# A change to a kernel

A Trainium2 kernel in raw Bass. Each change is traced through the code before it is run; then its result is given, and at the end why.

## The inputs

From the reference program:

~~~python
D_MODEL = 1024
BATCH = 1
SEQ = 512
DEPTH = 1
CHUNK = 64
N_PREV_CHUNKS = 8
BAND_CHUNKS = N_PREV_CHUNKS + 1
N_HEADS = 16
HEAD_DIM = 64
D_ATTN = N_HEADS * HEAD_DIM
D_CONV = D_MODEL
CONV_WIDTH = 3
MAX_REL = 256
D_FF = 4 * D_MODEL
N_BRANCHES = 2
EPS = 1e-6
NEG_INF = -1e30
DEPTH_2 = 2
F32 = jnp.float32
N_MIXERS = 4
GRID_W = 64
MEM_LEN = 256
NORM_EPS = 1e-6
ATT_HEADS = 16
ATT_KV_HEADS = 4
ATT_HEAD_DIM = D_MODEL // ATT_HEADS
ATT_Q_W = ATT_HEADS * ATT_HEAD_DIM
ATT_KV_W = ATT_KV_HEADS * ATT_HEAD_DIM
ROPE_THETA = 10000.0
WINDOW = 128
ATT_BLOCK = 128
NA_ROWS_MAX = 8
NA_COLS = 16
NA_QCOLS = 16
NA_KCOLS = NA_QCOLS + NA_COLS
X_HEADS = 4
X_HEAD_DIM = 128
X_W = X_HEADS * X_HEAD_DIM
HG_KEY_DIM = 128
HG_HEADS = D_MODEL // HG_KEY_DIM
HG_VAL_DIM = D_MODEL // HG_HEADS
HG_W = HG_HEADS * HG_KEY_DIM
HG_CHUNK = 16
SSM_INNER = 2 * D_MODEL
SSM_HEAD_DIM = 64
SSM_HEADS = SSM_INNER // SSM_HEAD_DIM
SSM_GROUPS = 8
SSM_HEADS_PER_GROUP = SSM_HEADS // SSM_GROUPS
def setup_inputs(seed=0):
    out = dict(first_inputs(seed))
    for name, value in second_inputs(seed + 1).items():
        if name != "x":
            out[name + "_2"] = value
    return out
def setup_inputs(seed=0):
    import zlib
    import numpy as np
    out = dict(_drawn_inputs(seed))
    spreads = {}
    factors = {'q_norm_g': 8.0,
     'k_norm_g': 8.0,
     'conv_b': 4.901,
     'b_gate': 8.0,
     'mem_norm_g_2': 4.602,
     'a_sink_2': 8.0,
     'b_lb_logits_2': 60.632,
     'ffn_conv_b_2': 4.283,
     'b_norm_g_2': 8.0}
    for name, (base, spread) in spreads.items():
        noise = np.random.default_rng([zlib.crc32(name.encode()), seed]).standard_normal(out[name].shape)
        drawn = base * np.exp(spread * noise) if base else spread * noise
        out[name] = jnp.asarray(drawn.astype(out[name].dtype))
    for name, factor in factors.items():
        out[name] = (out[name] * factor).astype(out[name].dtype)
    return out
~~~

## The kernel

This version passes the check below. Parts that the changes do not touch are left out, as marked.

~~~python
import itertools
from contextlib import ExitStack
import numpy as np
import concourse.bass as bass
from concourse import mybir
F32 = mybir.dt.float32
F32R = mybir.dt.float32r
ALU = mybir.AluOpType
ACT = mybir.ActivationFunctionType
P = 128
T = 512
D = 1024
DT = D // P
BLOCKS = T // P
# ... lines 15 to 19 left out
BANKS = 4
# ... lines 21 to 26 left out
MEM = 256
KV_HEADS = 4
X_HEADS = 4
FF2 = 2816 // P
HG_HEADS, HG_CHUNK = 8, 16
CHUNKS = T // HG_CHUNK
BLOCK_CHUNKS = P // HG_CHUNK
# ... lines 34 to 66 left out
        self.name, self.cbs, self.kt = name, cbs, kt
# ... lines 68 to 79 left out
class Order:
    def __init__(self, eng, own):
        self.eng, self.own, self.count, self.last = eng, own, {}, None
    def wait(self):
        if self.last is not None:
            self.eng.wait_ge(*self.last)
    def __call__(self, ins, sem=None):
        sem = self.own if sem is None else sem
        ins.then_inc(sem, 1)
        self.count[sem] = self.count.get(sem, 0) + 1
        self.last = (sem, self.count[sem])
# ... lines 91 to 95 left out
        self.first, self.tiles, self.second = first, tiles, second
# ... lines 97 to 100 left out
    def __init__(self, q, k, width, bias, scale, sink, v, out_part, out_cols, last, dst, heads_bias=None):
        self.q, self.k, self.width, self.bias, self.scale, self.sink = q, k, width, bias, scale, sink
        self.v, self.out_part, self.out_cols, self.last, self.dst = v, out_part, out_cols, last, dst
        self.heads_bias = heads_bias
def build(nc, stream, x_in, mem_in, consts_in, rope_in, params_in, masks_in, ext_in, out):
    stages = {}
    slot = cb = 0
    prev = None
    for name, cbs, kt in STAGES:
# ... lines 110 to 115 left out
    with ExitStack() as ctx:
        def sem(name):
            return ctx.enter_context(nc.semaphore(name))
        KB = 1024
# ... lines 120 to 126 left out
        h_hi = sb("h_hi", [DT, T], 64 * KB, F32R)
        h_lo = sb("h_lo", [DT, T], 80 * KB, F32R)
# ... lines 129 to 134 left out
        small = {}
# ... lines 136 to 144 left out
        ffn_tmp = sb("ffn_tmp", [2, T], at)
# ... lines 146 to 150 left out
        def ar(name, shape, kb, dtype=F32):
            return sb(name, shape, arena + int(kb * KB), dtype)
        square = ar("square", [2, T], 70)
        rms = ar("rms", [T], 74)
        rstd = ar("rstd", [T], 56)
# ... lines 156 to 175 left out
        o2 = ar("o2", [12, T], 0)
        o_lo2 = ar("o_lo2", [12, T], 0, F32R)
        o_hi2 = ar("o_hi2", [12, T], 24, F32R)
        o_hi3 = Joined(ar("o_hi_x", [X_HEADS, T], 24, F32R), X_HEADS, sb("o_hi_heads", [HG_HEADS, T], 80 * KB, F32R))
# ... lines 180 to 190 left out
        hg_in = [ar(f"hg_in{i}", [5, T], 24 + 10 * i) for i in range(2)]
        hg_v = ar("hg_v", [BLOCKS, P], 44)
# ... lines 193 to 195 left out
        hg_s_f, hg_s_b, hg_ke_f, hg_ke_b = [ar(n, [BLOCKS, P], 62 + 2 * i) for i, n in enumerate(
            ["hg_s_f", "hg_s_b", "hg_ke_f", "hg_ke_b"])]
# ... lines 198 to 204 stand in the diff
        end_f, end_b = ar("end_f", [3 * CHUNKS + 2], 93.5), ar("end_b", [3 * CHUNKS + 2], 95.5)
        def const(name, n=P):
            c = CONST_COLS[name]
            return consts[:, c:c + n]
        def param(name, i=0):
            c = PARAM_COLS[name]
            return params[:, c + i:c + i + 1]
        acc = [ctx.enter_context(nc.psum_tensor(f"acc{i}", [P, T], F32)) for i in range(BANKS)]
        ps_s = [ctx.enter_context(nc.psum_tensor(f"ps_s{i}", [P, T], F32)) for i in range(2)]
        ps_t = ctx.enter_context(nc.psum_tensor("ps_t", [P, T], F32))
        ps_o = ctx.enter_context(nc.psum_tensor("ps_o", [P, T], F32))
# ... lines 216 to 240 left out
        sq_ready = sem("sq_ready")
        sq_used = sem("sq_used")
# ... lines 243 to 257 left out
        pn_ready = sem("pn_ready")
        pt_made = sem("pt_made")
# ... lines 260 to 265 stand in the diff
        rope_ready = sem("rope_ready")
        gelu_ready = sem("gelu_ready")
# ... lines 268 to 273 left out
        hg_exp = sem("hg_exp")
        hg_rest = sem("hg_rest")
# ... lines 276 to 278 left out
        hg_ket = sem("hg_ket")
        hg_s = sem("hg_s")
# ... lines 281 to 286 stand in the diff
        for pair in range(HEADS // 2):
            for t, parity in itertools.product(range(BLOCKS), range(2)):
                h, off = 2 * pair + parity, HEAD_DIM * parity
                cols, last = slice(t * P, (t + 1) * P), parity == 1 and t == BLOCKS - 1
                units1.append(Unit(
# ... lines 292 to 303 left out
        for layer in range(2):
            for h in range(X_HEADS):
                for t in range(BLOCKS):
                    units_x[layer].append(Unit(
                        q=xq[:, h, t * P:(t + 1) * P], k=mem_k[layer][:, h, :], width=MEM, bias=small["zero"][:].to_broadcast([P, MEM]),
                        scale=float(P) ** -0.5, sink=None, v=[mem_v[layer][:, b, h * P:(h + 1) * P] for b in range(MEM // P)],
                        out_part=0, out_cols=(t * P, (t + 1) * P), last=t == BLOCKS - 1,
                        dst=o2[:, h + (0 if layer else DT), :]))
        CONV_TILES = stages["conv"].cbs * DT // len(units1)
        conv_turn = lambda c: ((c + 1) * DT - 1) // CONV_TILES + 1
        XQ_FIRST, XQ_TILES = 13, 3
        xq_turn = lambda c: ((c - XQ_FIRST + 1) * DT - 1) // XQ_TILES + 1
# ... lines 316 to 323 stand in the diff
        HEAD_TILES = [0, 8, 16, 26, 36, 40]
        b_in_turn = lambda j: ((j + 1) * DT - 1) // B_IN_TILES
# ... lines 326 to 346 left out
        def _(pool):
            def split(slot):
# ... lines 349 to 355 left out
                nc.gpsimd.tensor_tensor(lo, raw, f32(hi), ALU.subtract).then_inc(split_made, 1)
            nc.gpsimd.memset(small["zero"][:], 0.0).then_inc(zero_made, 1)
# ... lines 358 to 360 left out
        def lagged(cbs, first, upto):
            plan, nxt = {}, 0
            for c in range(first, cbs + 1):
                n_ = min(upto - nxt, upto if c == cbs else min(2, c - nxt))
                plan[c] = list(range(nxt, nxt + n_))
                nxt += n_
# ... lines 367 to 374 stand in the diff
                t_free[:] = [(sem_, value)]
            def three_passes(st, ps, s, t, x_hi, x_lo, k, cols):
# ... lines 377 to 382 left out
            def bank_free(st, c):
                if c < BANKS:
                    if st.prev is not None:
                        pe.wait_ge(st.prev.free, st.prev.cbs - BANKS + c + 1)
                else:
                    pe.wait_ge(st.free, c - (BANKS - 1))
# ... lines 389 to 413 left out
            def block_tiles(st, first, end, x_hi, x_lo, cols=T):
                for tile in range(first, end):
                    c, k = divmod(tile, st.kt)
                    if k == 0:
                        bank_free(st, c)
                    if tile % SLOT_TILES == 0:
                        pe.wait_ge(split_made, st.first_slot + tile // SLOT_TILES + 1)
                    three_passes(st, acc[st.bank(c)][:, 0:cols], (st.first_slot + tile // SLOT_TILES) % RING,
                                 tile % SLOT_TILES, x_hi, x_lo, k, cols)
# ... lines 423 to 432 left out
            def waits_for(sem_, first):
                return lambda k: pe.wait_ge(sem_, first + k + 1)
            def sum_square(i, tiles, ones, cols=T, sq=square):
                if i == 0:
                    n["rms"] += 1
                    take_t(rms_ready, n["rms"])
                pe.wait_ge(sq_ready, n["sq"] + 1)
                nc.tensor.matmul(ps_t[:, 0:cols], ones, sq[:, n["sq"] % sq.shape[1], 0:cols],
                                 start=(i == 0), stop=(i == tiles - 1)).then_inc(sq_used, 1)
                n["sq"] += 1
# ... lines 443 to 452 left out
            def rotate(st, i):
# ... lines 454 to 456 left out
                nc.tensor.matmul(ps_t[:], const("rot"), src, start=True, stop=True).then_inc(rope_rot, 1)
            def attention(units, p, p_t, also):
                u0 = n["unit"]
                def scores(j):
# ... lines 461 to 463 left out
                    if u0 + 2 * j >= 2:
                        pe.wait_ge(s_used, u0 + 2 * j)
# ... lines 466 to 472 left out
                def turn(i):
                    u = units[i]
                    take_t(pt_ready, u0 + i + 1)
                    pe.wait_ge(pn_ready, u0 + i + 1)
                    src = p[:, (u0 + i) % P_BUFS, :]
                    for b in range(u.width // P):
                        mm = nc.tensor.transpose(ps_t[:, b * P:(b + 1) * P], src[:, b * P:(b + 1) * P], const("ident"))
# ... lines 480 to 487 stand in the diff
                    for b, i in order if rows < P else sorted(order, key=lambda at: at[1]):
                        u = pair[i]
                        mm = nc.tensor.matmul(ps_o[u.out_part:u.out_part + rows, u.out_cols[0]:u.out_cols[1]], u.v[b],
                                              p_t[:, (u0 + 2 * j + i) % 2, b * P:(b + 1) * P],
                                              start=(b == 0), stop=(b == blocks - 1))
# ... lines 493 to 499 stand in the diff
                    scores(j + LOOK)
                    if j:
                        weigh(j - 1)
                    for i in (2 * j, 2 * j + 1):
                        turn(i)
                        for work in also.get(i, []):
# ... lines 506 to 513 left out
            lead(st, h_hi, h_lo, waits_for(h_ready, 0), first_norm)
# ... lines 515 to 535 left out
            looped(stages["out"], 4, h_hi, h_lo, ready=waits_for(m_ready, 0))
            for half in range(2):
                looped(stages[f"up{half}"], 4, h_hi, h_lo, ready=waits_for(h_ready, n["h"]),
# ... lines 539 to 541 left out
            def post_norm():
                n["rms"] += 1
                n["y"] += 1
                take_t(rms_ready, n["rms"])
                pe.wait_ge(y_sq_used, DT * n["y"])
                for b in range(BLOCKS):
# ... lines 548 to 554 stand in the diff
            def conv_mlp(layer):
                looped(stages[f"ffn_in{layer}"], 4, h_hi, h_lo, ready=waits_for(h_ready, n["h"]), then=input_norm)
                n["h"] += DT
                st = stages[f"ffn_out{layer}"]
                for c in range(st.cbs):
# ... lines 560 to 569 left out
            lead(st, h_hi, h_lo, waits_for(h_ready, n["h"]), input_norm)
# ... lines 571 to 579 left out
            mem_st = stages["memkv"]
# ... lines 581 to 586 left out
            also = {i: [] for i in range(len(units_win) + len(units_x[0]))}
            first_xq, end_xq = XQ_FIRST * DT, st.cbs * DT
            for i, a in enumerate(range(first_xq, end_xq, XQ_TILES)):
                also[i].append(lambda a=a: block_tiles(st, a, min(a + XQ_TILES, end_xq), h_hi, h_lo))
            also[MEM_SUMS].append(mem_sums)
            for k in range(DT):
                also[MEM_LEAD[k]].append(lambda k=k: mem_lead(k))
# ... lines 594 to 602 stand in the diff
            also[X_FIRST - 2 * LOOK - 1].append(mem_ready)
            out_st = stages["a_out"]
            def out_lead(k):
                pe.wait_ge(o_ready, DT + k + 1)
                lead_step(out_st, k, o_hi2, o_lo2)
# ... lines 608 to 617 left out
            lead(st, h_hi, h_lo, waits_for(h_ready, n["h"]), input_norm)
            n["h"] += DT
            def head_in(h, j):
                if h < HG_HEADS:
                    first = (X_HEADS + 5 * h) * DT
                    block_tiles(st, first + HEAD_TILES[j], first + HEAD_TILES[j + 1], h_hi, h_lo)
                else:
                    out_lead(2 * j)
                    out_lead(2 * j + 1)
# ... lines 627 to 629 left out
            first = X_HEADS * DT
            block_tiles(st, first, first + B_IN_TILES, h_hi, h_lo)
            pe.wait_ge(st.free, X_HEADS)
# ... lines 633 to 635 left out
            def head_scores(h, part):
                pe.wait_ge(hg_k[min(part, 1)], h + 1)
                qd, key, rest = (hg_qd_f, hg_qd_b), (hg_grow_f, hg_grow_b), hg_in[h % 2][:, 2:4, :]
                def own(d, bank, at):
                    for b in range(BLOCKS):
                        mm = nc.tensor.matmul(bank[:, at + b * P:at + (b + 1) * P], key[d][:, b * P:(b + 1) * P],
                                              qd[d][:, b * P:(b + 1) * P], start=True, stop=True)
                    return mm
                def level(d, i, bank, at):
                    half = HG_CHUNK << i
                    for b in range(BLOCKS):
                        cols = slice(b * P, (b + 1) * P)
                        if i == 0:
                            k_ = rest[:, d, cols]
                            q_ = qd[d][:, cols].rearrange("p (s x t) -> p s x t", x=2, t=half)[:, :, 1 - d, :]
                        else:
                            k_, q_ = hg_level_k[d][:, i - 1, cols], hg_level_q[d][:, i - 1, b * P // 2:(b + 1) * P // 2]
                        mm = nc.tensor.matmul(bank[:, at + b * P // 2:at + (b + 1) * P // 2], k_, q_, start=True, stop=True)
                    return mm
                if part == 0:
                    if h:
                        pe.wait_ge(hg_chain, h)
                    else:
                        pe.wait_ge(s_used, n["unit"])
                    own(0, ps_s[0], 0)
                    level(0, 0, ps_s[1], 0)
                    mm = level(0, 1, ps_s[1], T // 2)
                else:
                    pe.wait_ge(hg_s, 3 * h + part)
                    if part == 1:
                        level(0, 2, ps_s[0], 0)
                        level(1, 2, ps_s[0], T // 2)
                        level(1, 0, ps_s[1], 0)
                        mm = level(1, 1, ps_s[1], T // 2)
                    else:
                        mm = own(1, ps_s[0], 0)
                mm.then_inc(hg_st, 1)
# ... lines 673 to 677 left out
            def head_updates(h, d):
# ... lines 679 to 682 left out
                for b in range(BLOCKS - 1):
                    src = b + d
# ... lines 685 to 693 stand in the diff
                    if b:
                        parts.append((hg_state_f[:, b - 1, :], hg_qb_f[:, cols]))
                    if b < BLOCKS - 1:
                        parts.append((hg_state_b[:, b, :], hg_qb_b[:, cols]))
# ... lines 698 to 702 left out
            for h in range(HG_HEADS):
# ... lines 704 to 706 left out
                head_in(h + 1, 1)
                if h:
                    head_out(h - 1)
# ... lines 710 to 716 stand in the diff
                head_scores(h, 0)
                head_keys(h, 0)
                if h:
                    head_in(h + 1, 3)
                head_scores(h, 1)
                head_keys(h, 1)
                if h:
                    head_in(h + 1, 4)
                head_scores(h, 2)
                head_updates(h, 0)
# ... lines 727 to 739 stand in the diff
                    act.wait_ge(sq_used, n["sq"] - bufs + 1)
                nc.scalar.activation(sq[:, n["sq"] % bufs, 0:cols], src, ACT.Square).then_inc(sq_ready, 1)
                n["sq"] += 1
            def post_norm(st, sq=square):
                for i in range(DT):
                    if i < 2:
                        act.wait_ge(sq_used, n["sq"])
# ... lines 747 to 754 left out
                    nc.scalar.activation(sq[:, i % 2, :], src, ACT.Square).then_inc(y_sq, 1)
                n["y"] += 1
                root(n["y"], 1.0 / D, small["eps_d"][:], BLOCKS, summed=y_sum)
            def root(sums, scale, eps, cols=T, dst=rms, summed=sq_used):
                act.wait_ge(summed, sums)
                if n["rms"]:
                    act.wait_ge(rms_used, n["rms"])
                nc.scalar.activation(dst[:, 0:cols], ps_t[:, 0:cols], ACT.Sqrt, scale=scale, bias=eps).then_inc(rms_ready, 1)
                n["rms"] += 1
            def norm(src, sem_, first, cols=T, sq=square):
                for i in range(DT):
                    act.wait_ge(sem_, first + i + 1)
                    squared(src[:, i, 0:cols], cols, sq)
                root(n["sq"], 1.0 / D, small["eps_d"][:], cols)
            def attention(units, p, p_t, also):
                u0 = n["unit"]
                def exps(i):
# ... lines 772 to 774 left out
                    act.wait_ge(s_used, u0 + i + 1)
                    nc.scalar.activation(p[:, b, 0:u.width], p[:, b, 0:u.width], ACT.Exp, scale=-1.0,
                                         bias=small["neg_max"][:, b:b + 1],
                                         accum_out=small["row_sum"][:, b:b + 1]).then_inc(p_ready, 1)
                    if u.sink is not None:
                        nc.scalar.activation(small["sink_exp"][:, b:b + 1], u.sink[0], ACT.Exp,
                                             bias=small["neg_max"][:, b:b + 1]).then_inc(sink_ready, 1)
# ... lines 782 to 784 left out
                def take(i):
                    u, b = units[i], (u0 + i) % 2
                    act.wait_ge(pt_made, u0 + i + 1)
                    if u0 + i >= 2:
                        act.wait_ge(pv_done, u0 + i // 2 * 2)
                    nc.scalar.activation(p_t[:, b, 0:u.width], ps_t[:, 0:u.width], ACT.Copy).then_inc(pt_ready, 1)
                def load_bias(i):
                    if i >= len(units) or units[i].heads_bias is None or not units[i].heads_bias[1]:
                        return
                    h = units[i].heads_bias[0]
                    if h >= 2:
                        act.wait_ge(s_used, u0 + i - i % 2)
                    act.dma_start(toeplitz[:, h % 2, :], ext_in[h]).then_inc(bias_in[h % 2], 16)
                for i in range(2):
# ... lines 799 to 810 stand in the diff
            for part, (first, end) in enumerate(zip(X_CUTS[:-1], X_CUTS[1:])):
                act.wait_ge(x_loaded[part], 16)
                for i in range(first, end):
                    squared(x_res[:, i, :])
            root(DT, 1.0 / D, small["eps_d"][:])
# ... lines 816 to 823 left out
            nc.scalar.activation(small["lb_exp"][:], small["lb_exp"][:], ACT.Exp).then_inc(setup_act, 1)
            attention(units1, probs, probs_t, {})
            for c in range(2 * DT):
                act.wait_ge(stages["gate"].free, c + 1)
                nc.scalar.activation(gates[:, c, :], gates[:, c, :], ACT.Tanh, scale=0.5,
                                     bias=small["half_gate_b"][:, c:c + 1]).then_inc(gate_ready, 1)
# ... lines 830 to 843 left out
            also = {MEM_INPUT + 1 + i // 2: lambda i=i: mem_squares([i, i + 1]) for i in range(0, DT, 2)}
# ... lines 845 to 854 left out
            def head_act(h, j, func, done):
                if 0 <= h < HG_HEADS:
                    act.wait_ge(st.free, X_HEADS + 5 * h + j + 1)
                    t_ = hg_in[h % 2][:, j, :]
                    nc.scalar.activation(t_, t_, func).then_inc(done, 1)
            def head_in(h):
                for j in (2, 3):
                    head_act(h, j, ACT.Sigmoid, hg_sig)
                head_act(h, 0, ACT.Silu, hg_silu_q)
                head_act(h - 1, 4, ACT.Silu, hg_silu_g)
            def head_square(h):
# ... lines 866 to 872 stand in the diff
                    act.wait_ge(hg_u, 2 * h - 1 + d)
                nc.scalar.activation([hg_ke_f, hg_ke_b][d][:].rearrange("p b n -> p (b n)"), ps_t[:], ACT.Copy).then_inc(hg_ke, 1)
            def head_forget(h):
                if h == HG_HEADS:
                    return
                for d, key in enumerate([hg_key_f, hg_key_b]):
# ... lines 879 to 882 left out
                    nc.scalar.activation(key[:], hg_in[h % 2][:, 2 + d, :], ACT.Identity, scale=small["less_one"][:, i:i + 1],
                                         bias=small["one_less"][:, i:i + 1]).then_inc(hg_key[d], 1)
# ... lines 885 to 887 left out
            for h in range(HG_HEADS):
                for d in range(2):
# ... lines 890 to 892 left out
                    nc.scalar.activation(f_, f_, ACT.Ln, scale=small["one_less"][:, i:i + 1],
                                         bias=small["lower"][:, i:i + 1]).then_inc(hg_ln, 1)
                for d, (qd, grow) in enumerate([(hg_qd_f, hg_grow_f), (hg_qd_b, hg_grow_b)]):
                    act.wait_ge(hg_cum, 2 * h + d + 1)
                    b_ = hg_in[h % 2][:, 2 + d, :]
                    nc.scalar.activation(qd[:], b_, ACT.Exp).then_inc(hg_exp, 1)
                    nc.scalar.activation(grow[:], b_, ACT.Exp, scale=-1.0).then_inc(hg_exp, 1)
                for d, way in enumerate("fb"):
                    act.wait_ge(hg_rest, 2 * h + d + 1)
                    end, near, rest = (end_f, end_b)[d][:, 1:CHUNKS + 1], (near_f, near_b)[d][:], hg_in[h % 2][:, 2 + d, :]
                    nc.scalar.activation(small["decay_" + way][:], end, ACT.Exp)
                    nc.scalar.activation(near, near, ACT.Exp)
                    nc.scalar.activation(rest, rest, ACT.Exp).then_inc(hg_rest_exp, 1)
# ... lines 906 to 908 left out
                nc.scalar.activation(hg_v[:].rearrange("p b n -> p (b n)"), ps_t[:], ACT.Copy).then_inc(v_ready, 1)
# ... lines 910 to 919 left out
            gelus(1)
            post_norm(stages["ffn_out1"], sq=ffn_tmp)
# ... lines 922 to 928 stand in the diff
                    step(nc.vector.tensor_copy(hi, src))
                    step.wait()
                    step(nc.vector.tensor_tensor(lo, src, f32(hi), ALU.subtract), sem_)
                else:
                    step(nc.vector.tensor_scalar(hi, src, gain, None, ALU.mult))
                    step.wait()
                    step(nc.vector.scalar_tensor_tensor(lo, src, gain, f32(hi), ALU.mult, ALU.subtract), sem_)
            def invert_rms(dst, src=rms, cols=T):
                n["rms"] += 1
                dve.wait_ge(rms_ready, n["rms"])
                step.wait()
                step(nc.vector.reciprocal(dst[:, 0:cols], src[:, 0:cols]), rms_used)
# ... lines 941 to 996 left out
            def attention(units, p, also):
                u0 = n["unit"]
                def top(i):
                    u, b = units[i], (u0 + i) % P_BUFS
                    dve.wait_ge(s_ready, u0 + i + 1)
# ... lines 1002 to 1005 left out
                    if u0 + i >= P_BUFS:
                        dve.wait_ge(pt_made, u0 + i - P_BUFS + 1)
# ... lines 1008 to 1010 left out
                def scales(j):
# ... lines 1012 to 1015 left out
                    dve.wait_ge(p_ready, u0 + 2 * j + 2)
                    if units[2 * j].sink is not None:
                        n["sink"] += 2
                        dve.wait_ge(sink_ready, n["sink"])
                        step(nc.vector.tensor_tensor(total, total, small["sink_exp"][:, b:b + 2], ALU.add))
                        step.wait()
                    step(nc.vector.reciprocal(inverse, total))
                    step.wait()
# ... lines 1024 to 1035 stand in the diff
                        top(2 * j + 1)
                step.wait()
# ... lines 1038 to 1040 left out
                for j in range(len(units) // 2):
                    tops(j + LOOK)
# ... lines 1043 to 1054 stand in the diff
            dve.wait_ge(params_loaded, 16)
            for part, (first, end) in enumerate(zip(X_CUTS[:-1], X_CUTS[1:])):
                dve.wait_ge(x_loaded[part], 16)
                layer_input(x_res, lambda i: param("norm1_g", i), tiles=range(first, end))
# ... lines 1059 to 1127 left out
            also = {i: [] for i in range(len(units1) + 1)}
            for c in range(conv_st.cbs):
                also[conv_turn(c)].append(lambda c=c: conv(c))
            attention(units1, probs, also)
            for work in also[len(units1)]:
                work()
            for c in range(2 * DT):
# ... lines 1135 to 1140 stand in the diff
            dve.wait_ge(gate_ready, 2 * DT)
            for i in range(DT):
# ... lines 1143 to 1173 left out
            def conv_mlp(layer, next_gain):
# ... lines 1175 to 1197 left out
                take_y(stages[f"ffn_out{layer}"], ffn_tmp)
                add_norm(lambda i: param("norm_g", 32 * layer + 24 + i), next_gain)
# ... lines 1200 to 1206 stand in the diff
            st = stages["a_in"]
            plan = lagged(XQ_FIRST, BANKS, 10)
            for c in range(XQ_FIRST):
# ... lines 1210 to 1216 left out
                for i in plan.get(c, []):
                    dst = q_win[:, i, :] if i < DT else k_win[:, i - DT, :]
# ... lines 1219 to 1229 left out
            mem_st = stages["memkv"]
# ... lines 1231 to 1240 left out
            also = {i: [] for i in range(len(units_win) + len(units_x[0]))}
            for c in range(XQ_FIRST, st.cbs):
                also[xq_turn(c)].append(lambda c=c: scaled(st, c, xq[:, c - 12, :]))
            also[MEM_INPUT].append(lambda: dve.wait_ge(mem_loaded, 16))
            for i in range(DT):
                also[MEM_INPUT + i // 2].append(lambda i=i: layer_input(mem, lambda i: param("mem_g", i), MEM, [i]))
            also[MEM_SUMS + 1].append(lambda: invert_rms(rstd_in, cols=MEM))
            for c in range(mem_st.cbs):
# ... lines 1249 to 1260 stand in the diff
            st = stages["b_in"]
            for j in range(X_HEADS):
                scaled(st, j, xq[:, j, :])
            def head_in(h, j):
                if h < HG_HEADS:
                    scaled(st, X_HEADS + 5 * h + j, hg_in[h % 2][:, j, :])
                else:
                    for i in [(4, 5), (), (6, 7), (8, 9), (10,)][j]:
                        split_out(i, o_hi3)
            for t_ in hg_level_k:
# ... lines 1271 to 1276 stand in the diff
            for t_ in [end_f, end_b]:
                step.wait()
                step(nc.vector.memset(t_[:], 0.0))
            def near_of(d, side, level):
                return (near_f, near_b)[d][:, (3 * side + level) * CHUNKS:(3 * side + level + 1) * CHUNKS]
            def head_states(h):
                for d, state in enumerate([hg_state_f, hg_state_b]):
                    dve.wait_ge(hg_u, 2 * h + d + 1)
                    blk = small_of("block", d)
                    u_ = ps_s[1 - d][:, 0:(BLOCKS - 1) * P].rearrange("p (b n) -> p b n", n=P)
                    for i in range(BLOCKS - 1):
                        b = BLOCKS - 2 - i if d else i
                        done = hg_chain if d and i == BLOCKS - 2 else None
                        step.wait()
                        if i == 0:
                            step(nc.vector.tensor_copy(state[:, b, :], u_[:, b, :]), done)
                        else:
# ... lines 1294 to 1300 stand in the diff
                    dve.wait_ge(hg_ln, 2 * h + d + 1)
# ... lines 1302 to 1332 stand in the diff
                step.wait()
                step(nc.vector.tensor_tensor(qd[d][:], qd[d][:], hg_in[h % 2][:, 0, :], ALU.mult))
                step.wait()
                step(nc.vector.tensor_tensor(grow[d][:], grow[d][:], key[d][:], ALU.mult))
            def decayed(dst, src, d, side, level, half, done=None):
                by = near_of(d, side, level)
                if half is None:
                    src, dst, by = by_chunk(src), by_chunk(dst), by.unsqueeze(2).to_broadcast([P, CHUNKS, HG_CHUNK])
                else:
# ... lines 1342 to 1344 left out
                    dst = pick(dst) if side else dst.rearrange("p (s c t) -> p s c t", c=m, t=HG_CHUNK)
# ... lines 1346 to 1358 left out
            def head_blocks(h):
                if h:
                    dve.wait_ge(hg_o, h)
                for d in range(2):
                    decayed(qb[d][:], qd[d][:], d, 0, 2, None)
                    before, decay, blk = near_of(d, 0, 2), small_of("decay", d), small_of("block", d)
                    at_ = slice(0 if d else BLOCK_CHUNKS - 1, None, BLOCK_CHUNKS)
                    step.wait()
                    step(nc.vector.tensor_tensor(blk[:], before[:, at_], decay[:, at_], ALU.mult))
            def head_scores(h, part):
                dve.wait_ge(hg_st, 3 * h + part + 1)
                into = [hg_s_f, hg_s_b]
                def keep(d, level, bank, at, done=None):
                    m = MASK_COLS["fb"[d] + str(level)]
                    mask = masks[:, m:m + (P if level == 0 else P // 2)]
                    if level == 0:
                        dst = into[d][:]
                        dims = [P, BLOCKS, P]
                        src = bank[:, at:at + T].rearrange("p (b n) -> p b n", n=P)
                        mask = mask.unsqueeze(1).to_broadcast(dims)
                    else:
                        half = HG_CHUNK << (level - 1)
                        spans = P // half // 2
                        dst = into[d][:].rearrange("p b (s x t) -> p b s x t", x=2, t=half)[:, :, :, 1 - d, :]
                        src = bank[:, at:at + T // 2].rearrange("p (b s t) -> p b s t", b=BLOCKS, t=half)
                        mask = mask.rearrange("p (s t) -> p s t", t=half).unsqueeze(1).to_broadcast(
                            [P, BLOCKS, spans, half])
                    step.wait()
                    step(nc.vector.copy_predicated(dst, mask, src), done)
                if part == 0:
                    keep(0, 0, ps_s[0], 0)
                    keep(0, 1, ps_s[1], 0)
                    keep(0, 2, ps_s[1], T // 2, hg_s)
                elif part == 1:
                    keep(0, 3, ps_s[0], 0)
                    keep(1, 3, ps_s[0], T // 2)
                    keep(1, 1, ps_s[1], 0)
                    keep(1, 2, ps_s[1], T // 2, hg_s)
# ... lines 1397 to 1427 stand in the diff
            head_out(HG_HEADS - 1)
            split_out(X_HEADS + HG_HEADS - 1, o_hi3)
# ... lines 1430 to 1489 left out
    for name, cbs, kt in STAGES:
# ... lines 1491 to 1516 left out
~~~

## The check

Each version is built for the chip and then run in the instruction-level simulator with its race detector on. The run must end, and the outputs must be finite and agree with the reference within bounds. A version can fail by a data race, a semaphore race, a deadlock, NaN or inf, wrong values, a read of memory that it has not written, or a refusal by the build. The simulator fills memory that was never written with NaN and refuses most reads of bytes that still belong to an earlier tile.

## Change 1, to the kernel above

~~~diff
--- before.py
+++ after.py
@@ -198,7 +198,6 @@
         hg_level_q = [ar(f"hg_level_q{d}", [2, T // 2], 70 + 2 * d) for d in range(2)]
         hg_level_k = [ar(f"hg_level_k{d}", [2, T], 74 + 4 * d) for d in range(2)]
         hg_block_k = [ar(f"hg_block_k{d}", [T], 82 + 2 * d) for d in range(2)]
-        rstd_head = ar("rstd_head", [T], 88)
         hg_state_f = ar("hg_state_f", [BLOCKS - 1, P], 90)
         hg_state_b = ar("hg_state_b", [BLOCKS - 1, P], 92)
         near_f, near_b = ar("near_f", [6 * CHUNKS], 94), ar("near_b", [6 * CHUNKS], 94.75)
@@ -260,6 +259,7 @@
         pt_ready = sem("pt_ready")
         pv_done = sem("pv_done")
         o_taken = sem("o_taken")
+        o_copied = sem("o_copied")
         gate_ready = sem("gate_ready")
         conv_ready = sem("conv_ready")
         qk_ready = sem("qk_ready")
@@ -281,6 +281,9 @@
         hg_ke = sem("hg_ke")
         hg_u = sem("hg_u")
         hg_chain = sem("hg_chain")
+        hg_log = sem("hg_log")
+        hg_rstd = sem("hg_rstd")
+        hg_normed = sem("hg_normed")
         hg_o = sem("hg_o")
         stored = sem("stored")
         units1, units_win, units_x = [], [], [[], []]
@@ -316,8 +319,9 @@
         MEM_INPUT = xq_turn(stages["a_in"].cbs - 1)
         MEM_SUMS = MEM_INPUT + DT // 2 + 1
         MEM_LEAD = [MEM_INPUT + 1 + k for k in range(4)] + [MEM_SUMS, MEM_SUMS, MEM_SUMS + 1, MEM_SUMS + 2]
-        MEM_FIRST, MEM_TILES = MEM_LEAD[-1] + 2, 3
-        mem_turn = lambda c: MEM_FIRST + ((c - BANKS + 1) * DT - 1) // MEM_TILES + 1
+        MEM_FIRST, MEM_UNITS = MEM_LEAD[-1] + 2, 38
+        mem_cut = [(stages["memkv"].cbs - BANKS) * DT * i // MEM_UNITS for i in range(MEM_UNITS + 1)]
+        mem_turn = lambda c: MEM_FIRST + next(i for i in range(MEM_UNITS) if mem_cut[i + 1] >= (c - BANKS + 1) * DT) + 1
         A_OUT_TURNS = [2, 3, 4, 5, 6, 7, 8, 9, 10, 12, 15]
         X_FIRST = len(units_win)
         B_IN_TILES = 3
@@ -367,8 +371,13 @@
             return plan
         @block.tensor
         def _(pe):
-            n = {"sq": 0, "y": 0, "rms": 0, "v": 0, "unit": 0, "o": 0, "h": 0}
+            n = {"sq": 0, "y": 0, "rms": 0, "v": 0, "unit": 0, "o": 0, "copied": 0, "h": 0}
             t_free = []
+            def out_free():
+                if n["copied"]:
+                    pe.wait_ge(o_copied, n["copied"])
+                if n["o"]:
+                    pe.wait_ge(o_taken, n["o"])
             def take_t(sem_, value):
                 if t_free:
                     pe.wait_ge(*t_free[0])
@@ -480,8 +489,7 @@
                     mm.then_inc(pt_made, 1)
                 def weigh(j):
                     pair = units[2 * j:2 * j + 2]
-                    if n["o"]:
-                        pe.wait_ge(o_taken, n["o"])
+                    out_free()
                     pe.wait_ge(pt_ready, u0 + 2 * j + 2)
                     blocks, rows = pair[0].width // P, pair[0].v[0].shape[1]
                     order = [(b, i) for b in range(blocks) for i in range(2)]
@@ -493,7 +501,7 @@
                         if b == blocks - 1:
                             mm.then_inc(pv_done, 1)
                     if pair[1].last:
-                        n["o"] += 1
+                        n["copied"] += 1
                 for j in range(LOOK):
                     scores(j)
                 for j in range(len(units) // 2):
@@ -548,7 +556,7 @@
                     mm = nc.tensor.matmul(ps_t[:, b:b + 1], rstd_in[:, b * P:(b + 1) * P], const("ones")[:, 0:1],
                                           start=True, stop=True)
                 mm.then_inc(y_sum, 1)
-                pe.wait_ge(o_taken, n["o"])
+                out_free()
                 pe.wait_ge(y_diag, n["y"])
                 nc.tensor.matmul(ps_o[:], const("ones"), normed[:, 1, :], start=True, stop=True).then_inc(y_rstd, 1)
                 n["o"] += 1
@@ -594,9 +602,9 @@
             for c in range(BANKS, mem_st.cbs):
                 if c % 8 >= 4:
                     also[mem_turn(c) + 1].append(lambda c=c: transpose_v(mem_st, c, normed[:, c % 2, :], MEM // P))
-            for i in range((mem_st.cbs - BANKS) * DT // MEM_TILES):
-                first = BANKS * DT + MEM_TILES * i
-                also[MEM_FIRST + i].append(lambda first=first: block_tiles(mem_st, first, first + MEM_TILES, h_hi, h_lo, MEM))
+            for i in range(MEM_UNITS):
+                first, end = BANKS * DT + mem_cut[i], BANKS * DT + mem_cut[i + 1]
+                also[MEM_FIRST + i].append(lambda first=first, end=end: block_tiles(mem_st, first, end, h_hi, h_lo, MEM))
             def mem_ready():
                 pe.wait_ge(stages["a_in"].free, stages["a_in"].cbs)
                 pe.wait_ge(mem_st.free, mem_st.cbs)
@@ -685,9 +693,14 @@
                     mm = nc.tensor.matmul(bank[:, b * P:(b + 1) * P], [hg_ke_f, hg_ke_b][d][:, src, :], hg_v[:, src, :],
                                           start=True, stop=True)
                 mm.then_inc(hg_u, 1)
+            def head_sum(h):
+                take_t(hg_log, h + 1)
+                pe.wait_ge(sq_ready, n["sq"] + 1)
+                nc.tensor.matmul(ps_t[:], const("ones"), ffn_tmp[:, 0, :], start=True, stop=True).then_inc(sq_used, 1)
+                n["sq"] += 1
             def head_out(h):
                 pe.wait_ge(hg_chain, h + 1)
-                pe.wait_ge(o_taken, n["o"])
+                out_free()
                 for b in range(BLOCKS):
                     cols = slice(b * P, (b + 1) * P)
                     parts = [(hg_v[:, b, :], hg_s_f[:, b, :]), (hg_v[:, b, :], hg_s_b[:, b, :])]
@@ -710,7 +723,7 @@
                 transpose_v(st, X_HEADS + 5 * h + 1, hg_in[h % 2][:, 1, :])
                 head_in(h + 1, 2)
                 if h:
-                    sum_square(0, 1, const("ones"), sq=ffn_tmp[:, 0:1, :])
+                    head_sum(h - 1)
                 else:
                     head_in(1, 3)
                     head_in(1, 4)
@@ -727,13 +740,13 @@
             head_updates(HG_HEADS - 1, 1)
             out_lead(10)
             head_out(HG_HEADS - 1)
-            sum_square(0, 1, const("ones"), sq=ffn_tmp[:, 0:1, :])
+            head_sum(HG_HEADS - 1)
             out_lead(11)
             mixer_out(stages["b_out"], o_hi3)
             conv_mlp(1)
         @block.scalar
         def _(act):
-            n = {"sq": 0, "y": 0, "rms": 0, "unit": 0}
+            n = {"sq": 0, "y": 0, "rms": 0, "unit": 0, "rstd": 0}
             def squared(src, cols=T, sq=square):
                 bufs = sq.shape[1]
                 if n["sq"] >= bufs:
@@ -799,12 +812,19 @@
                     load_bias(i)
                 for i in range(2 * LOOK):
                     exps(i)
+                def out_of(j):
+                    if units[2 * j + 1].last:
+                        act.wait_ge(pv_done, u0 + 2 * j + 2)
+                        nc.scalar.activation(units[2 * j + 1].dst, ps_o[:], ACT.Copy).then_inc(o_copied, 1)
                 for j in range(len(units) // 2):
                     for i in (2 * j, 2 * j + 1):
                         take(i)
+                        if j and i == 2 * j:
+                            out_of(j - 1)
                         exps(i + 2 * LOOK)
                         if i in also:
                             also[i]()
+                out_of(len(units) // 2 - 1)
                 n["unit"] += len(units)
             act.dma_start(params[:], params_in).then_inc(params_loaded, 16)
             act.wait_ge(setup_done, 1)
@@ -866,7 +886,13 @@
                 act.wait_ge(hg_o, h + 1)
                 squared(ps_o[:], sq=ffn_tmp[:, 0:1, :])
             def head_root():
-                root(n["sq"], 1.0 / P, small["eps_v"][:], dst=ffn_tmp[:, 1, :])
+                act.wait_ge(sq_used, n["sq"])
+                if n["rstd"]:
+                    act.wait_ge(hg_normed, n["rstd"])
+                nc.scalar.activation(ffn_tmp[:, 1, :], ps_t[:], ACT.Ln, scale=1.0 / P, bias=small["eps_v"][:]).then_inc(hg_log, 1)
+                n["rstd"] += 1
+                act.wait_ge(hg_log, n["rstd"])
+                nc.scalar.activation(ffn_tmp[:, 1, :], ffn_tmp[:, 1, :], ACT.Exp, scale=-0.5).then_inc(hg_rstd, 1)
             def head_keys(h, d):
                 act.wait_ge(hg_ket, 2 * h + d + 1)
                 if h:
@@ -922,7 +948,7 @@
         @block.vector
         def _(dve):
             step = Order(dve, dve_own)
-            n = {"y": 0, "rms": 0, "v": 0, "unit": 0, "sink": 0}
+            n = {"y": 0, "rms": 0, "v": 0, "unit": 0, "sink": 0, "o": 0}
             def split(src, hi, lo, sem_, gain=None):
                 step.wait()
                 if gain is None:
@@ -1024,12 +1050,6 @@
                     for i in range(2):
                         part = p[:, b + i, 0:units[2 * j + i].width]
                         step(nc.vector.tensor_scalar(part, part, inverse[:, i:i + 1], None, ALU.mult), pn_ready)
-                def out_of(j):
-                    u = units[2 * j + 1]
-                    if u.last:
-                        dve.wait_ge(pv_done, u0 + 2 * j + 2)
-                        step.wait()
-                        step(nc.vector.tensor_copy(u.dst, ps_o[:]), o_taken)
                 def tops(j):
                     if 2 * j < len(units):
                         top(2 * j)
@@ -1043,12 +1063,10 @@
                     for work in also.get(2 * j, []):
                         work()
                     scales(j + 1)
-                    if j:
-                        out_of(j - 1)
                     for work in also.get(2 * j + 1, []):
                         work()
-                out_of(len(units) // 2 - 1)
                 n["unit"] += len(units)
+                n["o"] += sum(u.last for u in units)
             for dst, value in [("eps_d", EPS), ("eps_q", HEAD_DIM * EPS), ("eps_v", EPS)]:
                 step.wait()
                 step(nc.vector.memset(small[dst][:], value), setup_done if dst == "eps_v" else None)
@@ -1135,6 +1153,7 @@
                 if c < DT:
                     split(y_conv[:, c, :], y_hi[:, c, :], y_lo[:, c, :], y_ready)
                 else:
+                    dve.wait_ge(o_copied, c - DT + 1)
                     split(o_all[:, c - DT, :], o_hi1[:, c - DT, :], o_lo1[:, c - DT, :], o_ready)
                 scaled(stages["gate"], c, gates[:, c, :])
             st = stages["proj"]
@@ -1200,7 +1219,9 @@
             def mixer_out(layer):
                 take_y(stages["ab"[layer] + "_out"], square)
                 add_norm(lambda i: param("norm_g", 32 * layer + 8 + i), lambda i: param("norm_g", 32 * layer + 16 + i))
-            def split_out(i, o_hi):
+            def split_out(i, o_hi, taken=None):
+                if taken is not None:
+                    dve.wait_ge(o_copied, taken)
                 split(o2[:, i, :], o_hi[:, i, 0:T], o_lo2[:, i, :], o_ready)
             layer_input(x_res, lambda i: param("norm_g", i))
             invert_rms(rstd_in)
@@ -1249,12 +1270,13 @@
                 also[MEM_FIRST + c // 2 - 1 if c < BANKS else mem_turn(c)].append(lambda c=c: mem_block(c))
                 if c >= BANKS:
                     also[mem_turn(c) + 1].append(lambda c=c: mem_tokens(c))
+            first_o = n["o"]
             for i in range(DT):
-                also[X_FIRST + i].append(lambda i=i: split_out(i, o_hi2))
+                also[X_FIRST + i].append(lambda i=i: split_out(i, o_hi2, first_o + i + 1))
             for j in range(X_HEADS - 1):
-                also[X_FIRST + max(DT, BLOCKS * (j + 1) + 1)].append(lambda j=j: split_out(DT + j, o_hi2))
+                also[X_FIRST + max(DT, BLOCKS * (j + 1) + 1)].append(lambda j=j: split_out(DT + j, o_hi2, first_o + DT + j + 1))
             attention(units_win + units_x[0], probs2, also)
-            split_out(DT + X_HEADS - 1, o_hi2)
+            split_out(DT + X_HEADS - 1, o_hi2, n["o"])
             mixer_out(0)
             conv_mlp(0, lambda i: param("norm_g", 32 + i))
             invert_rms(rstd_in)
@@ -1271,6 +1293,7 @@
                 step.wait()
                 step(nc.vector.memset(t_[:], 0.0))
             attention(units_x[1], probs2, {b_in_turn(j): [lambda j=j: head_in(0, j)] for j in range(5)})
+            dve.wait_ge(pv_done, n["unit"])
             by_chunk = lambda ap: ap.rearrange("p (c t) -> p c t", t=HG_CHUNK)
             key, qd, grow, qb = (hg_key_f, hg_key_b), (hg_qd_f, hg_qd_b), (hg_grow_f, hg_grow_b), (hg_qb_f, hg_qb_b)
             small_of = lambda name, d: small[name + "_" + "fb"[d]]
@@ -1294,7 +1317,7 @@
                             over = b + d
                             step(nc.vector.scalar_tensor_tensor(state[:, b, :], state[:, b + 2 * d - 1, :], blk[:, over:over + 1],
                                                                 u_[:, b, :], ALU.mult, ALU.add), done)
-            def head_decays(h):
+            def head_sums(h):
                 for d in range(2):
                     b_ = hg_in[h % 2][:, 2 + d, :]
                     way = slice(None) if d == 0 else slice(None, None, -1)
@@ -1302,31 +1325,25 @@
                     step.wait()
                     step(nc.vector.tensor_tensor_scan(b_[:, way], const("reset", T), b_[:, way], 0.0, ALU.mult, ALU.add),
                          hg_cum)
-                if h:
-                    head_states(h - 1)
-                else:
-                    for s_ in (hg_s_f, hg_s_b):
-                        step.wait()
-                        step(nc.vector.memset(s_[:], 0.0))
-                for d in range(2):
-                    b_, end, near = hg_in[h % 2][:, 2 + d, :], (end_f, end_b)[d], (near_f, near_b)[d]
-                    step.wait()
-                    step(nc.vector.tensor_copy(
-                        end[:, 1:3 * CHUNKS + 1].rearrange("p (l c) -> p l c", c=CHUNKS),
-                        by_chunk(b_)[:, :, 0 if d else HG_CHUNK - 1].unsqueeze(1).to_broadcast([P, 3, CHUNKS])))
-                    for side in range(2):
-                        back = d != side
-                        way = slice(None, None, -1) if back else slice(None)
-                        at_, reset = (2, 2 * CHUNKS) if back else (0, 0)
-                        to = near[:, 3 * side * CHUNKS:3 * (side + 1) * CHUNKS]
-                        step.wait()
-                        step(nc.vector.tensor_tensor_scan(to[:, way], end[:, at_:at_ + 3 * CHUNKS][:, way],
-                                                          const("span_reset", 5 * CHUNKS)[:, reset:reset + 3 * CHUNKS], 0.0,
-                                                          ALU.add, ALU.mult))
-                    dve.wait_ge(hg_exp, 4 * h + 2 * d + 2)
-                    step.wait()
-                    step(nc.vector.tensor_tensor(by_chunk(b_), end[:, 1:CHUNKS + 1].unsqueeze(2).to_broadcast(
-                        [P, CHUNKS, HG_CHUNK]), by_chunk(b_), ALU.subtract), hg_rest)
+            def head_decays(h, d):
+                b_, end, near = hg_in[h % 2][:, 2 + d, :], (end_f, end_b)[d], (near_f, near_b)[d]
+                step.wait()
+                step(nc.vector.tensor_copy(
+                    end[:, 1:3 * CHUNKS + 1].rearrange("p (l c) -> p l c", c=CHUNKS),
+                    by_chunk(b_)[:, :, 0 if d else HG_CHUNK - 1].unsqueeze(1).to_broadcast([P, 3, CHUNKS])))
+                for side in range(2):
+                    back = d != side
+                    way = slice(None, None, -1) if back else slice(None)
+                    at_, reset = (2, 2 * CHUNKS) if back else (0, 0)
+                    to = near[:, 3 * side * CHUNKS:3 * (side + 1) * CHUNKS]
+                    step.wait()
+                    step(nc.vector.tensor_tensor_scan(to[:, way], end[:, at_:at_ + 3 * CHUNKS][:, way],
+                                                      const("span_reset", 5 * CHUNKS)[:, reset:reset + 3 * CHUNKS], 0.0,
+                                                      ALU.add, ALU.mult))
+                dve.wait_ge(hg_exp, 4 * h + 2 * d + 2)
+                step.wait()
+                step(nc.vector.tensor_tensor(by_chunk(b_), end[:, 1:CHUNKS + 1].unsqueeze(2).to_broadcast(
+                    [P, CHUNKS, HG_CHUNK]), by_chunk(b_), ALU.subtract), hg_rest)
             def head_queries(h, d):
                 dve.wait_ge(hg_silu_q, h + 1)
                 dve.wait_ge(hg_key[d], h + 1)
@@ -1397,31 +1414,39 @@
                 else:
                     keep(1, 0, ps_s[0], 0, hg_s)
             def head_out(h):
-                invert_rms(rstd_head, ffn_tmp[:, 1, :])
-                step.wait()
-                step(nc.vector.scalar_tensor_tensor(o2[:, X_HEADS + h, :], ps_o[:], param("b_norm_g", h), rstd_head[:], ALU.mult, ALU.mult),
+                dve.wait_ge(hg_rstd, h + 1)
+                step.wait()
+                step(nc.vector.scalar_tensor_tensor(o2[:, X_HEADS + h, :], ps_o[:], param("b_norm_g", h), ffn_tmp[:, 1, :], ALU.mult, ALU.mult),
                      o_taken)
                 dve.wait_ge(hg_silu_g, h + 1)
                 step.wait()
-                step(nc.vector.tensor_tensor(o2[:, X_HEADS + h, :], o2[:, X_HEADS + h, :], hg_in[h % 2][:, 4, :], ALU.mult))
+                step(nc.vector.tensor_tensor(o2[:, X_HEADS + h, :], o2[:, X_HEADS + h, :], hg_in[h % 2][:, 4, :], ALU.mult), hg_normed)
+            x_o = n["o"]
+            for s_ in (hg_s_f, hg_s_b):
+                step.wait()
+                step(nc.vector.memset(s_[:], 0.0))
             for h in range(HG_HEADS):
-                head_decays(h)
+                head_sums(h)
+                head_decays(h, 0)
+                if h:
+                    head_states(h - 1)
                 head_in(h + 1, 0)
                 head_queries(h, 0)
                 head_levels(h, 0)
+                head_decays(h, 1)
                 head_in(h + 1, 1)
                 head_queries(h, 1)
                 head_levels(h, 1)
+                head_scores(h, 0)
+                head_in(h + 1, 2)
                 head_blocks(h)
-                head_in(h + 1, 2)
                 if h:
                     head_out(h - 1)
-                head_scores(h, 0)
                 head_in(h + 1, 3)
                 head_scores(h, 1)
                 if h == HG_HEADS - 2:
                     for i in range(X_HEADS):
-                        split_out(i, o_hi3)
+                        split_out(i, o_hi3, x_o)
                 head_in(h + 1, 4)
                 head_scores(h, 2)
             head_states(HG_HEADS - 1)
~~~

### Trace

1. Hunks in order.
 - `rstd_head` (2 KiB) is dropped; `o_copied`, `hg_log`, `hg_rstd`, `hg_normed` are added.
 - The memkv tiles are cut into `MEM_UNITS` 38 pieces instead of threes.
 - PE gets `out_free()`; attention counts `n["copied"]`, while post_norm and head_out keep `n["o"]`.
 - `head_sum` replaces `sum_square` for heads.
 - ACT gets `out_of`, copying `ps_o` to `dst`; `head_root` becomes Ln then Exp on `ffn_tmp[:, 1, :]`.
 - DVE loses `out_of`, gains `o_copied` waits before splits and a `pv_done` wait.
 - DVE `head_decays` is divided, `head_states` and `head_scores(h, 0)` move, and the `hg_s` memsets go before the loop.

2. Does `ps_o` change hands safely in attention? PE `weigh(j)` calls `out_free()`, waiting `o_copied >= n["copied"]`. ACT's `out_of(j-1)` waits `pv_done >= u0+2j`, one increment per unit. For units1 the first `last` is unit 7: ACT waits pv_done 8, copies, o_copied becomes 1; PE's `n["copied"]` is 1 before the next weigh. A cycle? `out_of(j-1)` follows `take(2j)`, fed by PE `turn(2j)` in loop j; `weigh(j)` is in loop j+1. `take(2j)` itself already waits `pv_done` u0+2j. No cycle. The final pair has its `out_of` after the loop.

3. Consumers of the copies. Units1 gives 8 copies (eight pairs); the gate loop waits `c - DT + 1`, 1 to 8. Layer a: `first_o` = 8; tile i waits 9 to 16, X tile j waits 17 to 19, the last one 20. Layer b: `x_o` = 24. DVE at X_FIRST+7 wants copy 16, the last window pair, which ACT issues after `take(X_FIRST)`. X tile 2 at X_FIRST+13 wants unit +11's pair, issued after `take(X_FIRST+12)`; DVE has called `scales` for that pair, and its `tops(j + LOOK)` covers the `exps` ACT meets first. PE's last `out_lead(10)` turn is at offset 15, later than 13. These waits are satisfiable.

4. Can ACT's write to `o2` overtake DVE's earlier use of those bytes? ACT waits pv_done, whose matmul followed `pn_ready` from DVE's normalization, itself chained by `step.wait()`. So older DVE work, and PE reads before that matmul, are ordered ahead. The skew against the old place is about one pair; buffer placements partly lie in left-out lines.

5. The counts in post_norm and head_out: `o_taken` is now counted only for post_norm and heads, matching PE's `n["o"]`; the head_out increment itself lies in left-out lines, unchanged. `out_free()` waits both counters, so `ps_o` is not overwritten under an ACT copy.

6. The memkv cut. `c % 8 >= 4` suggests 16 column blocks, so 96 tiles, `mem_cut[38]` = 96. Trips: i=0 covers 0 to 2, i=19 covers 48 to 49, i=37 covers 93 to 95. Block 15 ends when `mem_cut[i+1] >= 96`, i=37. If a_in has 16 blocks, `xq_turn(15)` = 8, MEM_SUMS 13, MEM_FIRST 17; the last tiles sit at unit 54, `mem_turn(15)` = 55, tokens at 56. `X_FIRST` is then 64 by 16 heads times 4 blocks and `mem_ready` is at 63-2*LOOK: 59 or 57 for LOOK 2 or 3. It fits; LOOK itself is left out. The one-unit lag of DVE behind PE is the same as with threes.

7. Head normalization. `head_sum(h)`: `take_t(hg_log, h+1)` waits the preceding ps_t user and records hg_log h+1, which ACT's Ln produces after reading `ps_t`. ACT Ln waits `sq_used`, then `hg_normed >= h` before overwriting `ffn_tmp[:, 1, :]`; DVE raises hg_normed in the gate multiply, after `step.wait()` on the read. The Exp waits hg_log h+1 on its own input. DVE waits `hg_rstd` h+1. All three engines drop their `n["rms"]` increment together, so later `rms_ready` counts agree. Values: exp(-0.5 ln(mean + eps)) with eps positive is the reciprocal root. ACT alone raises hg_log and hg_rstd, so no mixed increments.

8. The `hg_s` hazard: `head_scores(h, 0)` now runs before `head_blocks(h)`, which held `dve.wait_ge(hg_o, h)`. Does copy_predicated overwrite `hg_s_f` while PE `head_out(h-1)` reads it? DVE waits `hg_st >= 3h+1`, attached to a matmul issued after `head_out(h-1)` on PE. The Trainium skill's TensorE page states that matmuls start and complete in program order, so the increment covers the old reads. `hg_qb` is still written after the `hg_o` wait.

9. Moved `head_states(h-1)`: it now waits behind `head_decays(h, 0)`, needing hg_exp 4h+2. Could ACT be blocked on `hg_chain` through `hg_o` first? ACT's exps follow Ln(h) with only an `hg_cum` wait between. If `head_square(h-1)` stood before Ln(h), the earlier kernel would already stop, since `hg_ln` preceded its head_states too; thus it stands after. `blk` is still read before `head_blocks(h)` rewrites it, and head_decays(h, 0) touches only near_f, end_f and the head's own hg_in.

10. Is `head_decays(h, 1)` behind `head_queries(h, 0)` a cycle? ACT waits `hg_rest` 2h+2 there. `head_queries` needs `hg_silu_q` and `hg_key[0]`; `head_forget` reads `hg_in` planes 2 and 3 before Ln rewrites them, so it must precede Ln(h). `head_in(h+1, 0)` needs a PE block issued before PE's `head_in(h+1, 1)`, with no call on rest. `head_levels(h, 0)` should need `hg_rest_exp` 2h+1, which ACT raises before waiting for the second; that wait value is in left-out lines. Per-direction `hg_k[d]` and `2*h+d+1` forms fit that.

11. Bank progress: PE block (h+1, 3) needs (h, 4) freed, and (h+1, 4) needs (h+1, 0), both before DVE's `head_scores(h, 0)`. For h=0 PE runs head_in(1, 2..4) before its scores; the same two frees suffice. For h=7, `out_lead(6)` comes after PE `head_scores(7, 0)`, and DVE splits 6 and 7 after its own. DVE `head_out(h-1)` waits hg_rstd h: ACT's head_square and PE's head_sum precede PE scores. `head_in(h+1, 4)` still follows head_out(h-1), which reads the same hg_in plane.

12. Setup memsets: `dve.wait_ge(pv_done, n["unit"])` replaces the wait lost with `out_of`, so end_f, end_b and hg_s are written only after the last attention matmul.

13. The riskiest new access is copy_predicated into `hg_s_f` ahead of `hg_o`; `dve.wait_ge(hg_st, 3 * h + part + 1)` closes it. What remains is the unseen wait in head_levels. The forecast is a pass.

Verdict before the run: it passes the check (chance of passing: 82 in 100).

### Result

The version passed the check. It also gave the right result on a Trainium2 chip.

## Why change 1 passed

A near version read memory that it had not written, or went out of bounds:

~~~text
RuntimeError: Attempt to read data for sbuf tensor mem_v1_104 (id: 61) accessed memory that's potentially conflicting with
  - end_f_146 (line 122, 
~~~

From that version to this one:

~~~diff
--- before.py
+++ after.py
@@ -1294,4 +1294,5 @@
                 step(nc.vector.memset(t_[:], 0.0))
             attention(units_x[1], probs2, {b_in_turn(j): [lambda j=j: head_in(0, j)] for j in range(5)})
+            dve.wait_ge(pv_done, n["unit"])
             by_chunk = lambda ap: ap.rearrange("p (c t) -> p c t", t=HG_CHUNK)
             key, qd, grow, qb = (hg_key_f, hg_key_b), (hg_qd_f, hg_qd_b), (hg_grow_f, hg_grow_b), (hg_qb_f, hg_qb_b)
@@ -1422,5 +1423,4 @@
                 step(nc.vector.tensor_tensor(o2[:, X_HEADS + h, :], o2[:, X_HEADS + h, :], hg_in[h % 2][:, 4, :], ALU.mult), hg_normed)
             x_o = n["o"]
-            dve.wait_ge(pv_done, n["unit"])
             for s_ in (hg_s_f, hg_s_b):
                 step.wait()
~~~

The easiest place to break is the end of the last attention. The removed `out_of` carried `dve.wait_ge(pv_done, u0 + 2 * j + 2)` on DVE, and its final call, `out_of(len(units) // 2 - 1)`, kept DVE from going on until every matmul over `units_x[1]` had finished. With the copy on ACT, nothing of that wait stays on DVE.

The next DVE writes are the memsets of `end_f` and `end_b`, then of `hg_s_f` and `hg_s_b`. The matmuls read `mem_v[layer]`.

The near version placed `dve.wait_ge(pv_done, n["unit"])` just before the `hg_s` memsets, after those of `end_f` and `end_b`. Its message names a read of `mem_v1_104` against `end_f_146`: PE still had values to read in bytes that `end_f` had taken. The passing version puts the same wait directly after `attention(...)`. Since `n["unit"]` has by then grown by the units just done and `pv_done` rises once per unit, none of these memsets precedes the last read.

The rule comes from the message and the check: most reads of bytes that still belong to another tile are refused, this one among them. The address of `mem_v1` is not printed, so the overlap rests on the message. The version also gave the right result on the chip; no chip run of the near version is shown.

The trace in hindsight. The forecast was right. Step 12 decided it: it named the wait lost with `out_of` and the `end_f` and `end_b` writes it must precede. Step 13 ranked `hg_s_f` as riskiest instead; step 8 had closed that one through `hg_st`.

Step 6 is false in "i=0 covers 0 to 2": `mem_cut[1]` is 96 // 38 = 2, so the trip covers tiles 0 and 1.

Steps 9 and 10 rested on left-out lines: the place of `head_square`, the wait in `head_levels`, the instructions that raise `hg_k`. Step 6 took 16 memkv blocks from a hint, and LOOK is unprinted. The pass settles that none of these deadlocks in this version.

To carry over. When a copy moves to another engine, list the waits that leave the old engine with it, and check that a replacement stands ahead of that engine's first later write into reused bytes, here the `end_f` memset and not only the `hg_s` ones.
